# A change to a kernel

A Trainium2 kernel in raw Bass. Each change is traced through the code before it is run; then its result is given, and at the end why.

## The inputs

From the reference program:

~~~python
D_MODEL = 1024
BATCH = 1
SEQ = 512
DEPTH = 2
D_FF = 2816
EPS = 1e-6
FOURIER_GROUPS = 8
FOURIER_GROUP_DIM = 128
FOURIER_WIDTH = FOURIER_GROUPS * FOURIER_GROUP_DIM
DIL_PAIRS = ((128, 1), (512, 4), (2048, 16))
DIL_HEADS_PER_GROUP = 2
DIL_HEAD_DIM = 64
DIL_HEADS = DIL_HEADS_PER_GROUP * len(DIL_PAIRS)
DIL_WIDTH = DIL_HEADS * DIL_HEAD_DIM
DIL_OUT_WIDTH = DIL_HEADS_PER_GROUP * DIL_HEAD_DIM
DIFF_HEADS = 4
DIFF_HEAD_DIM = 64
DIFF_QK_WIDTH = DIFF_HEADS * 2 * DIFF_HEAD_DIM
DIFF_V_DIM = 2 * DIFF_HEAD_DIM
DIFF_V_WIDTH = DIFF_HEADS * DIFF_V_DIM
SUBLN_EPS = 1e-5
Q_BLOCK = 128
IN_WIDTH = FOURIER_WIDTH + 3 * DIL_WIDTH + 2 * DIFF_QK_WIDTH + DIFF_V_WIDTH
N_BRANCHES = 3
NUM_BUCKETS = 32
MAX_DISTANCE = 1024
N_BIAS_HEADS = DIL_HEADS + DIFF_HEADS
NEG_INF = -1e30
DEPTH_2 = 1
MEM_LEN = 256
ATTN_HEADS = 8
ATTN_KV_HEADS = 2
ATTN_HEAD_DIM = 64
ATTN_GROUP = ATTN_HEADS // ATTN_KV_HEADS
WINDOW = 128
ATTN_BLOCK = 128
ROPE_THETA = 10000.0
DN_HEADS = 4
def setup_inputs(seed=0):
    out = dict(first_inputs(seed))
    for name, value in second_inputs(seed + 1).items():
        if name != "x":
            out[name + "_2"] = value
    return out
def setup_inputs(seed=0):
    import zlib
    import numpy as np
    out = dict(_drawn_inputs(seed))
    spreads = {}
    factors = {'b_gate': 7.071,
     'g_dn_out_2': 4.432,
     'attn_sink_2': 8.0,
     'g_mix_post_2': 3.453,
     'g_cross_pre_2': 4.494,
     'g_mem_2': 2.917,
     'g_cross_post_2': 13.168,
     'g_ffn_pre_2': 11.047,
     'g_ffn_post_2': 22.847}
    for name, (base, spread) in spreads.items():
        noise = np.random.default_rng([zlib.crc32(name.encode()), seed]).standard_normal(out[name].shape)
        drawn = base * np.exp(spread * noise) if base else spread * noise
        out[name] = __import__('jax').numpy.asarray(drawn.astype(out[name].dtype))
    for name, factor in factors.items():
        out[name] = (out[name] * factor).astype(out[name].dtype)
    return out
~~~

## The kernel

This version passes the check below. Parts that the changes do not touch are left out, as marked.

~~~python
from contextlib import ExitStack, contextmanager
import numpy as np
import concourse.bass as bass
from concourse import mybir
F32 = mybir.dt.float32
F32R = mybir.dt.float32r
I32 = mybir.dt.int32
ALU = mybir.AluOpType
ACT = mybir.ActivationFunctionType
AX = mybir.AxisListType
ds = bass.ds
P = 128
S = 512
D = 1024
KT = D // P
# ... lines 16 to 19 left out
LAST_JOBS = 492
# ... lines 21 to 25 left out
class Count:
# ... lines 27 to 31 left out
    def now(self, key):
        value = self.n.get(key, self.first.get(key, 0))
        for reg, per in self.loops:
            if per.get(key, 0):
                value = reg * per[key] + value
        return value
    def up(self, key, by=1):
        self.n[key] = self.n.get(key, self.first.get(key, 0)) + by
        return by
    def next(self, key, by=1):
        self.up(key, by)
        return self.now(key)
    def take(self, key):
        value = self.now(key)
        self.up(key)
        return value
    @contextmanager
    def loop(self, eng, n, per):
        start = dict(self.n)
        if self.loops and self.carrier:
            eng.sem_inc(self.carrier, 1)
        with eng.Fori(0, n) as i:
            self.loops.append((i, per))
            yield i
            self.loops.pop()
        got = {k: v - start.get(k, self.first.get(k, 0)) for k, v in self.n.items()}
        got = {k: v for k, v in got.items() if v}
        assert got == {k: v for k, v in per.items() if v}, ("a loop's counts are", got, per)
        for k, v in got.items():
            self.n[k] += (n - 1) * v
LAYER_COLS = {"g_mix": 0, "g_ffn2": 8, "g_next": 16, "b_gate": 24, "subln": 48, "neg_lam": 49, "one_less": 50, "lam_init": 51, "g_square": 52}
LC = 60
TAIL = {n: 2 * LC + 8 * i for i, n in enumerate(
# ... lines 65 to 125 left out
    for kind, (at, size) in VEC.items():
# ... lines 127 to 131 left out
    for at, size in VEC.values():
# ... lines 133 to 167 left out
def build(nc, jobs, x_in, small_in, mem_in, pos_in, rel_in, lam_in, dft_in, hot_in, eye_in,
          window_in, chunk_in, swap_in, rows8_in, out):
    NJ = jobs.shape[0]
    with ExitStack() as ctx:
        def sb(name, shape, dt=F32):
            return ctx.enter_context(nc.sbuf_tensor(name, shape, dt))
        def sem(name):
            return ctx.enter_context(nc.semaphore(name))
        raw = sb("raw", [P, 2, KT * P])
        w_hi = sb("w_hi", [P, 2, KT * P], F32R)
        w_lo = sb("w_lo", [P, 2, KT * P], F32R)
        x = sb("x", [P, KT, S])
        u_hi = sb("u_hi", [P, KT, S], F32R)
        u_lo = sb("u_lo", [P, KT, S], F32R)
        m_hi = sb("m_hi", [P, KT, S], F32R)
        m_lo = sb("m_lo", [P, KT, S], F32R)
        T = sb("T", [P, 8, S])
        gr, sg, ur, hf, xsq, acc, std = (T[:, i] for i in range(7))
        rs = sb("rs", [P, S])
        ones = sb("ones", [P, P])
        pt = sb("pt", [P, 30, S])
# ... lines 189 to 198 left out
        eps = sb("eps", [P, 3])
        ex = sb("ex", [P, 7, S])
        banks = ctx.enter_context(nc.psum_tensor("ps", [P, 8, S], F32))
        ps = [banks[:, i] for i in range(8)]
        x_in_part = [sem(f"x_in_part{i}") for i in range(4)]
        raw_full = [[sem(f"raw_full{i}_half{half}") for half in range(2)] for i in range(2)]
        hi_done = [sem(f"hi_done{i}") for i in range(2)]
        job_half = [sem(f"job_half{i}") for i in range(2)]
        lo_done = [sem(f"lo_done{i}") for i in range(2)]
        job_done = [sem(f"job_done{i}") for i in range(2)]
        evac = [sem(f"evac{i}") for i in range(2)]
        names = """loaded setup_in mixer_in tile_squared par_ready vec_ready vec_stored tab_full silu_done h_done
            m_hi_done m_ready square_done acc_step u_hi_done u_ready stat_done std_done dve_step act_step
            out_done z_full z_act folded middle_full middle_copied pq_full q_copied y_done vt_full vt_done
            sc_full sc_free max_done exp_done prob_done tr_full tr_copied pv_full pv_copied ut_full
            ut_copied rows_full rows_copied mixw_exp mixw_done shares_stored shares_in oT_done total_done
            x_done tab2_in rope_full rope_done conv_done conv_silu rows_step gain_squared angles_ready
# ... lines 216 to 222 stand in the diff
         sc_full, sc_free, max_done, exp_done, prob_done, tr_full, tr_copied, pv_full, pv_copied, ut_full, ut_copied,
         rows_full, rows_copied, mixw_exp, mixw_done, shares_stored, shares_in, oT_done, total_done, x_done, tab2_in,
         rope_full, rope_done, conv_done, conv_silu, rows_step, gain_squared, angles_ready, tables_ready, tab3_in,
# ... lines 226 to 232 stand in the diff
        (rows_in, cross_full, chunk_terms, decay_done, next_ready, level_full, turn_copied, level_done, gates_done,
         values_ready, keys_ready, weights_ready, query_out, chunk_full, y_copied, outputs_done, state_done, rest_done) = [[sem(f"{n}{d}") for d in range(2)] for n in lane_names.split()]
        FIRST = {k + str(i): 1 for k in ("job", "slot", "half", "evac") for i in range(2)}
# ... lines 236 to 238 left out
        JOB = {f"{k}{s}": 1 for k in ("job", "evac") for s in range(2)}
        PJOB = {**JOB, "lo0": 2, "lo1": 2}
        AJOB = {**JOB, "raw0": 16, "raw1": 16, "slot0": 1, "slot1": 1, "half0": 1, "half1": 1}
        flat = pt[:, :, :].rearrange("p a n -> p (a n)")
        ident = eye[:, 0:P]
# ... lines 244 to 246 left out
        MIX_PART = 14
# ... lines 248 to 268 left out
        def tokens(r, row):
# ... lines 270 to 274 left out
        AQ, AK, AV, DQ, DK, DV, AB, DG, AO = 0, 4, 5, 6, 10, 14, 18, 19, 24
# ... lines 276 to 281 left out
        ktok = tabt[:, 0:4]
        chunk = tabt[:, 4:7].rearrange("p a n -> p (a n)")[:, 0:16 * P - 14 * 64]
        rows8 = pt[0:8, 28:30].rearrange("p a n -> p (a n)")
# ... lines 285 to 290 stand in the diff
        negative_g = stats[:, 160:192].rearrange("p (c r) -> p c r", c=4)
        key_gate = stats[:, 192:224].rearrange("p (c r) -> p c r", c=4)
        strip = stats[:, 256:268]
# ... lines 294 to 296 left out
        LANE = [[T[:, i] for i in range(7)], [pt[:, i] for i in range(6)] + [pt[:, 23]]]
# ... lines 298 to 310 left out
            return strip[:, 3 - h:11 - h]
        mem_squares = rs[:, :]
        beta_rows = T[0:8, 7]
# ... lines 314 to 320 stand in the diff
            i, j = f // 2, (f % 2) * 2 + t
            return pt[:, 24 + i, j * P:j * P + P]
        def value_bank(t, half):
# ... lines 324 to 330 left out
        CORNERS = (slice(0, 64), slice(64, 128))
# ... lines 332 to 365 left out
        FILL_BANK = (3, 6, 7, 3, 2, 3, 6, 7, 2, 3, 6, 7, 2, 3, 2, 6)
# ... lines 367 to 373 left out
        def _(sp):
# ... lines 375 to 377 left out
            def refill(i):
                for s in range(2):
                    for half in range(2):
                        w = half_of(half)
                        sp.wait_ge(lo_done[s], i * 2 + (half + 1))
                        sp.dma_start(raw[:, s, w], jobs[ds(i * 2 + s, 1), :, w].rearrange("o p n -> p (o n)")).then_inc(raw_full[s][half], 16)
            refill(0)
            refill(1)
            sp.wait_ge(vec_copied, 2)
            sp.dma_start(vec_dram, vec_sb).then_inc(vec_stored, 16)
            with sp.Fori(2, LANE_JOBS // 2) as i:
                refill(i)
            for d in range(2):
                sp.wait_ge(weights_ready[d], 4)
            with sp.Fori(LANE_JOBS // 2, NJ // 2) as i:
                refill(i)
            if NJ % 2:
                for half in range(2):
# ... lines 396 to 410 stand in the diff
                w = half_of(half)
                pool.tensor_tensor(w_lo[:, s, w], raw[:, s, w], w_hi[:, s, w].bitcast(F32), ALU.subtract).then_inc(lo_done[s], 1)
            for s in range(2):
                pool.sem_inc(lo_done[s], 2)
            def jobs_low(first, end):
                with pool.Fori(first, end) as i:
                    for s in range(2):
                        for half in range(2):
                            pool.wait_ge(hi_done[s], i * 2 + (half + 1))
                            low(s, half)
            def gates(d, s):
                g_row, ends = four(g_of[d]), decay_ends[d][s % 3]
                last = P - 1 if d == 0 else 0
# ... lines 424 to 490 left out
            for k in range(KT):
                if 1 <= k < 3:
                    pool.wait_ge(hi_done[0], CROSS_JOBS + k)
                    low(0, k - 1)
                pool.wait_ge(term_done, k + 1)
                pool.tensor_tensor(x[:, k], x[:, k], pt[:, k], ALU.add).then_inc(x_done, 1)
            for half in range(2):
                pool.wait_ge(hi_done[1], CROSS_JOBS + half + 1)
                low(1, half)
            jobs_low(CROSS_JOBS // 2 + 1, LAST_JOBS // 2)
# ... lines 501 to 516 stand in the diff
            for s in range(2):
                pe.sem_inc(job_done[s], 1)
                pe.sem_inc(job_half[s], 1)
            def job(s, hi, lo, ks=range(KT), ready=None, n=S, stat=False):
                pe.wait_ge(evac[s], c.take(f"evac{s}"))
                product(s, s, hi, lo, ks, ready, n, stat).then_inc(job_done[s], c.up(f"job{s}"))
                if stat is True:
                    statistic(n)
            def product(s, bank, hi, lo, ks, ready=None, n=S, stat=False):
                for k in ks:
                    if k in (0, KT // 2):
                        pe.wait_ge(lo_done[s], c.next(f"lo{s}"))
                    if ready:
                        pe.wait_ge(ready[0], ready[1] + (k + 1))
# ... lines 531 to 533 left out
                    last = pe.matmul(ps[bank][:, 0:n], w_hi[:, s, w], lo[:, k, 0:n], start=False, stop=k == ks[-1])
                    if k in (KT // 2 - 1, 0) and (k > 0 or KT // 2 - 1 not in ks) and k != ks[-1]:
                        last.then_inc(job_half[s], 1)
                    if stat == "tiles":
                        pe.wait_ge(tile_squared, c.next("tile_squared"))
# ... lines 539 to 542 left out
            def half_job(s, half, hi, lo, ready):
# ... lines 544 to 546 left out
                for k in range(half * KT // 2, (half + 1) * KT // 2):
# ... lines 548 to 552 left out
                    last = pe.matmul(ps[s][:, :], w_hi[:, s, w], lo[:, k], start=False, stop=k == KT - 1)
# ... lines 554 to 557 left out
            def part_of_job(s, hi, lo, ks, ready=None, n=KT):
                if 0 in ks:
                    pe.wait_ge(evac[s], c.take(f"evac{s}"))
                for k in ks:
                    if k in (0, KT // 2):
                        pe.wait_ge(lo_done[s], c.next(f"lo{s}"))
                    if ready:
                        pe.wait_ge(ready[0], ready[1] + (k + 1))
                    w = slice(k * P, k * P + P)
                    pe.matmul(ps[s][:, :], w_hi[:, s, w], hi[:, k], start=k == 0, stop=False)
                    pe.matmul(ps[s][:, :], w_lo[:, s, w], hi[:, k], start=False, stop=False)
                    last = pe.matmul(ps[s][:, :], w_hi[:, s, w], lo[:, k], start=False, stop=k == n - 1)
                    if k == KT // 2 - 1:
                        last.then_inc(job_half[s], 1)
                    if k == n - 1:
                        last.then_inc(job_done[s], c.up(f"job{s}"))
            def first_pair(hi, lo, n, ready):
                part_of_job(0, hi, lo, range(n - 1), ready, n)
# ... lines 576 to 581 stand in the diff
            def statistic_columns():
                pe.wait_ge(acc_step, c.next("acc", 8))
                for r in range(4):
                    mm = pe.matmul(ps[7][:, r:r + 1], acc[:, r * P:r * P + P], ones[:, 0:1], start=True, stop=True)
                mm.then_inc(stat_done, c.up("stat"))
            def rows_of_columns():
                for r in range(4):
# ... lines 589 to 608 stand in the diff
                    pe.wait_ge(z_act, c.take("z_act") - 1)
                    for part in range(4):
                        mm = pe.matmul(ps[2 + g % 2][:, part * P:part * P + P], pt[:, g, part * P:part * P + P],
                                       dft_c if part < 2 else dft_s, start=True, stop=True)
                    mm.then_inc(z_full, c.up("z_full"))
                def dilated_row(i):
                    if i >= 2:
                        pe.wait_ge(rows_copied, c.take("rows_copied"))
                    else:
                        c.up("rows_copied")
                    for r in range(4):
                        mm = pe.transpose(ps[6 if i == 1 else 7][0:2, r * P:r * P + P], (nmax if i < 3 else total)[:, i % 3, r], ident)
# ... lines 621 to 763 left out
            def mixers():
                ready = (u_ready, c.now("u"))
# ... lines 766 to 778 left out
                with c.loop(pe, 4, PJOB):
                    for s in range(2):
                        pe.wait_ge(evac[s], c.take(f"evac{s}"))
                        ready = (m_ready, c.now("m")) if s == 0 else None
# ... lines 783 to 793 left out
            def second():
                ready = (u_ready, c.now("u"))
# ... lines 796 to 828 left out
                with c.loop(pe, 2, PJOB):
                    job(0, m_hi, m_lo)
                    job(1, m_hi, m_lo)
                value_job(4)
                statistic_columns()
                value_job(5)
                rows_of_columns()
                value_job(6)
                value_job(7)
                m0 = c.now("m")
                c.up("m", 8)
# ... lines 840 to 861 stand in the diff
                    mm = pe.transpose(ps[6][:, r * P:r * P + P], pt[:, AV, r * P:r * P + P], ident)
                mm.then_inc(vt_full, c.up("vt_full"))
                part_of_job(0, u_hi, u_lo, range(4))
# ... lines 865 to 867 left out
                def scores(u):
                    j, r = divmod(u, 4)
                    pe.wait_ge(sc_free, c.take("sc_free"))
                    lo, hi = max(r - 1, 0) * P, min(r + 2, 4) * P
# ... lines 872 to 906 left out
            def key_products(i, other, ch):
                cs, bank = slice(ch * P, ch * P + P), four(ps[FILL_BANK[i]][:, :])
# ... lines 909 to 915 left out
            def delta_net():
# ... lines 917 to 937 left out
                for d in range(2):
                    cs = tokens_of(d, 0)
# ... lines 940 to 1124 left out
            def update(d, s, m):
# ... lines 1126 to 1128 left out
                if m < 6:
                    for t in range(2):
                        for p in range(2):
                            for b in range(2):
                                rows, at = CORNERS[p], (2 * b + t) * 64
# ... lines 1134 to 1209 left out
        def _(act):
# ... lines 1211 to 1215 left out
            def split(s, half):
                if half == 0:
                    act.wait_ge(raw_full[s][0], c.next(f"raw{s}", 16))
                    act.wait_ge(job_half[s], c.take(f"half{s}"))
                else:
                    act.wait_ge(raw_full[s][1], c.now(f"raw{s}"))
                    act.wait_ge(job_done[s], c.take(f"slot{s}"))
                act.activation(w_hi[:, s, half_of(half)], raw[:, s, half_of(half)], ACT.Copy).then_inc(hi_done[s], 1)
            def pump(s):
                split(s, 0)
                split(s, 1)
# ... lines 1227 to 1231 left out
                act.activation(xsq[:, 0:n], tile(x, k, n), ACT.Square, scale=weight).then_inc(square_done, c.up("square"))
                act.activation(tile(u_hi, k, n), tile(x, k, n), ACT.Copy, scale=gain).then_inc(u_hi_done, c.up("u_hi"))
# ... lines 1234 to 1236 left out
            def deviation_columns():
                act.wait_ge(stat_done, c.next("stat"))
                act.activation(std_columns, ps[7][:, 0:4], ACT.Sqrt, bias=eps[:, 0:1], scale=1.0 / D).then_inc(std_done, c.up("std"))
# ... lines 1240 to 1245 left out
                act.activation(tile(m_hi, k), hf if src is None else src, ACT.Copy).then_inc(m_hi_done, c.up("m_hi"))
# ... lines 1247 to 1253 left out
            def ffn(before, finish, pumped=False):
                for part, n in enumerate(FF_PARTS):
                    if part or not pumped:
                        pump(1)
                    if part == 0:
                        before()
                        deviation()
                    pump(0)
                    gate(gr, sg, 0, ACT.Silu)
                    with c.loop(act, n - 1, {**AJOB, "silu": 1, "h": 1, "m_hi": 1}) as i:
                        pump(1)
                        upper(i)
                        skip(1)
                        pump(0)
                        gate(gr, sg, 0, ACT.Silu)
                    c.up("m", n)
                    pump(1)
                    upper(n - 1)
                    skip(1)
                    pump(0)
                    if part < 2:
                        skip(0)
                        skip(1)
                        with c.loop(act, 3, AJOB):
                            pump(1)
                            pump(0)
                            skip(0)
                            skip(1)
                    else:
                        finish()
# ... lines 1284 to 1317 left out
                act.activation(tile(m_hi, g), T[:, 7 if g % 2 == 0 else 3], ACT.Copy).then_inc(m_hi_done, c.up("m_hi"))
# ... lines 1319 to 1394 left out
                    act.activation(tile(m_hi, 1 + h), ps[7 - h % 2][:, :], ACT.Copy, scale=subln).then_inc(m_hi_done, c.up("m_hi"))
# ... lines 1396 to 1448 left out
            def step(ins):
                ins.then_inc(act_step, c.up("act"))
                act.wait_ge(act_step, c.now("act"))
            def column(at, k):
                return small[:, at + k:at + k + 1] if isinstance(k, int) else small[:, ds(k + at, 1)]
# ... lines 1454 to 1459 left out
            def squares(s, k):
                c.up(f"job{s}")
                act.wait_ge(evac[s], c.next(f"evac{s}"))
                act.activation(xsq, tile(pt, k), ACT.Square).then_inc(square_done, c.up("square"))
            def pairs_with_squares(at):
                with c.loop(act, 4, {**AJOB, "square": 2}) as i:
                    pump(1)
                    squares(0, i * 2 + at)
                    pump(0)
                    squares(1, i * 2 + (at + 1))
            def last_squares():
                squares(0, 0)
                with c.loop(act, 2, {**AJOB, "square": 2}) as i:
                    pump(1)
                    squares(1, i * 2 + 1)
                    pump(0)
# ... lines 1476 to 1483 stand in the diff
                act.dma_start(window, window_in).then_inc(tab2_in, 16)
                act.dma_start(swap, swap_in).then_inc(tab2_in, 16)
# ... lines 1486 to 1520 left out
                for k in range(KT):
                    prepare_m(k)
                    if k in (2, 4):
                        split(1, k // 2 - 1)
# ... lines 1525 to 1528 left out
                skip(1)
                cross()
# ... lines 1531 to 1553 stand in the diff
                act.activation(T[:, k], x[:, k], ACT.Square).then_inc(tile_squared, 1)
            def memory_values():
                act.wait_ge(job_done[1], c.now("job1"))
                for t in range(2):
                    for half in range(2):
                        out = pt[:, 24 + 2 * half:26 + 2 * half, :].rearrange("p i (m t n) -> p i m t n", m=2, t=2)[:, :, :, t]
                        ins = act.activation(out, value_bank(t, half)[:, :].rearrange("p (i m n) -> p i m n", i=2, m=2), ACT.Copy,
                                             scale=rs_mem_columns[:, t:t + 1])
# ... lines 1562 to 1611 left out
            def delta_net():
                def turned_out(f):
                    act.wait_ge(ut_full, c.next("ut_full"))
                    act.activation(tile(m_hi, f), ps[7 - f % 2][:, :], ACT.Copy).then_inc(m_hi_done, c.up("m_hi"))
# ... lines 1616 to 1632 left out
                def values(d, s):
                    ch = chunk_of(d, s)
                    act.wait_ge(chunk_full[d], output_count(s - 1))
                    for h in range(4):
                        ins = act.activation(four(VALUES[d])[:, h], pt[:, DV + h, tokens_of(d, s)], ACT.Copy,
                                             scale=bcol[:, ch, 4 * d + h:4 * d + h + 1])
                    ins.then_inc(values_ready[d], 1)
                def keys(d, s):
                    act.wait_ge(decay_done[d], decay_count(s))
                    act.wait_ge(chunk_full[d], state_count(s - 1))
                    for h in range(4):
                        ins = act.activation(four(KEYS[d])[:, h], ktok[:, h, tokens_of(d, s)], ACT.Copy,
                                             scale=decay_ends[d][s % 3][:, h:h + 1])
# ... lines 1646 to 1794 left out
            def cross():
# ... lines 1796 to 1798 left out
                        act.activation(tile(u_hi, 2 * h + f), ps[5 + f][:, :], ACT.Copy).then_inc(u_hi_done, c.up("u_hi"))
                for h in range(4):
                    pump(1)
                    for q2 in range(2):
                        act.wait_ge(max_done, c.next("max"))
                        for q in range(2):
                            ins = act.activation(T[:, 0, q * 256:q * 256 + 256], ps[2][:, q * 256:q * 256 + 256], ACT.Exp, scale=0.0625,
                                                 bias=stats[:, 48 + q:49 + q], accum_out=stats[:, 52 + q:53 + q])
# ... lines 1807 to 1845 left out
        def _(dve):
# ... lines 1847 to 1860 left out
            def step(ins):
                ins.then_inc(dve_step, c.up("dve"))
                dve.wait_ge(dve_step, c.now("dve"))
# ... lines 1864 to 1867 left out
                dve.tensor_tensor(acc[:, 0:n], acc[:, 0:n], xsq[:, 0:n], ALU.add).then_inc(acc_step, c.up("acc"))
# ... lines 1869 to 1902 left out
            def ffn(gain):
                reciprocal_rms()
                for part, n in enumerate(FF_PARTS):
                    with c.loop(dve, n, {**JOB, "silu": 1, "h": 1, "m_hi": 1, "m": 1}) as i:
                        ff_tile(i)
                    if part < 2:
                        with c.loop(dve, 4, JOB) as i:
                            for s in range(2):
                                residual(s, i * 2 + s, 0.5)
                    else:
                        residual_tiles(0.5, gain)
# ... lines 1914 to 1951 left out
            def dilated(g):
# ... lines 1953 to 1959 left out
                for h in range(2):
# ... lines 1961 to 1963 left out
                    if g == 0:
                        dve.memset(l[:, 0:64], -1e30)
                        dve.memset(l[:, 960:1024], -1e30)
                        for r in range(4):
                            lo, hi = (64 if r == 0 else 0), (192 if r == 3 else 256)
# ... lines 1969 to 2008 left out
            def mix_step(i):
                g = (i + 1) // 2
                dst = pt[:, MIX_PART + (g > 0)]
# ... lines 2012 to 2086 left out
            def mixers():
# ... lines 2088 to 2112 left out
                for s in range(2):
                    dve.wait_ge(evac[s], c.now(f"evac{s}"))
                def merged(m):
# ... lines 2116 to 2119 left out
                    step(dve.tensor_tensor(std, xsq, tile(pt, m + YC), ALU.mult))
                    dve.tensor_tensor(hf, hf, std, ALU.add).then_inc(h_done, c.up("h"))
                    lower(m)
                merged(0)
                with c.loop(dve, 7, {**JOB, "silu": 2, "dve": 3, "h": 1, "m_hi": 1, "m": 1}) as m:
                    scaled(0, gr)
                    scaled(1, ur)
                    merged(m + 1)
# ... lines 2128 to 2137 stand in the diff
                dve.tensor_tensor(acc, acc, xsq, ALU.add).then_inc(acc_step, c.up("acc"))
            def normed_term(k, at, gain):
                return dve.scalar_tensor_tensor(out=pt[:, k + at], in0=pt[:, k + at], scalar=column(TAIL[gain], k), in1=rs_rows[:, :],
                                                op0=ALU.mult, op1=ALU.mult).then_inc(term_done, c.up("term"))
            def normed_input(k):
                dve.scalar_tensor_tensor(out=tile(x, k), in0=tile(x, k), scalar=column(TAIL["g_final"], k), in1=rs_first[:, :],
                                         op0=ALU.mult, op1=ALU.mult).then_inc(x_done, c.up("x"))
            def kept(s, k):
                dve.wait_ge(job_done[s], c.next(f"job{s}"))
                dve.tensor_copy(tile(pt, k), ps[s][:, :]).then_inc(evac[s], c.up(f"evac{s}"))
                add_squares()
            def mixed_outputs():
# ... lines 2150 to 2155 left out
                step(dve.reciprocal(rs_first[:, :], rs_first[:, :]))
                step(dve.memset(acc, 0.0))
# ... lines 2158 to 2161 left out
                for k in (4, 6):
                    pair(k)
                for s in range(2):
# ... lines 2165 to 2173 stand in the diff
                for r in range(4):
                    dve.tensor_scalar(rs[:, r * P:r * P + P], ident, rs_columns[:, r:r + 1], None, ALU.mult).then_inc(diag_done, c.up("diag"))
                dve.wait_ge(rs_full, c.next("rs_full"))
            def second():
# ... lines 2178 to 2193 left out
                def cross_input(k):
                    dve.wait_ge(u_hi_done, c.next("u_hi"))
                    dve.scalar_tensor_tensor(out=tile(m_lo, k), in0=tile(x, k), scalar=column(TAIL["g_cross_pre"], k),
                                             in1=tile(m_hi, k).bitcast(F32), op0=ALU.mult, op1=ALU.subtract).then_inc(m_ready, c.up("m"))
                rms_columns()
                for k in range(KT + 2):
                    if k < KT:
                        normed_term(k, 0, "g_mix_post")
                    if k >= 2:
                        cross_input(k - 2)
                reciprocal_rms()
                for s in range(2):
# ... lines 2206 to 2217 stand in the diff
                        ff_tile(i)
                    if part == 0:
                        with c.loop(dve, 4, JOB) as i:
                            for s in range(2):
                                dve.wait_ge(job_done[s], c.next(f"job{s}"))
                                dve.tensor_copy(tile(pt, i * 2 + s), ps[s][:, :]).then_inc(evac[s], c.up(f"evac{s}"))
# ... lines 2224 to 2241 stand in the diff
                step(dve.tensor_copy(ang, pos_i))
                step(dve.tensor_scalar(ang, ang, small[:, INV_FREQ:INV_FREQ + 1], None, ALU.mult))
                step(dve.tensor_scalar(k, ang, float(1 / (2 * np.pi)), ROUND, ALU.mult, ALU.add))
# ... lines 2245 to 2260 left out
            def window_attention():
# ... lines 2262 to 2304 left out
                def key_share(r):
                    cs = slice(r * P, r * P + P)
# ... lines 2307 to 2310 left out
                def sums_of(chunks):
                    for ch in chunks:
                        cs = slice(ch * P, ch * P + P)
# ... lines 2314 to 2351 left out
            def convolution(i):
                src, dst = pt[:, DQ + i], T[:, 6 + i % 2]
# ... lines 2354 to 2363 left out
            def delta_net():
# ... lines 2365 to 2368 left out
                def first_decays(d):
                    g_row = four((ps[2], ps[4])[d][:, :])
                    g, dk = gcol[:, chunk_of(d, 0), 4 * d:4 * d + 4], four(decay_of[d][0])
                    ends, last = decay_ends[d][0], P - 1 if d == 0 else 0
# ... lines 2373 to 2685 left out
~~~

## The check

Each version is built for the chip and then run in the instruction-level simulator with its race detector on. The run must end, and the outputs must be finite and agree with the reference within bounds. A version can fail by a data race, a semaphore race, a deadlock, NaN or inf, wrong values, a read of memory that it has not written, or a refusal by the build. The simulator fills memory that was never written with NaN and refuses most reads of bytes that still belong to an earlier tile.

## Change 1, to the kernel above

~~~diff
--- before.py
+++ after.py
@@ -216,7 +216,7 @@
             tables_ready tab3_in row_terms row_exps rows_stored pool_step vm_done diag_done rs_full
             inner_loops logits_ready lam_done vec_copied term_done x_added x_summed x_copied x_kept
             key_squared key_sums bc_full bc_read columns_ready fill_full fill_copied mem_loaded
-            input_squared input_added mem_squared mem_added query_norms"""
+            input_squared input_added mem_squared mem_added query_norms tokens_full tokens_kept"""
         (loaded, setup_in, mixer_in, tile_squared, par_ready, vec_ready, vec_stored, tab_full, silu_done, h_done,
          m_hi_done, m_ready, square_done, acc_step, u_hi_done, u_ready, stat_done, std_done, dve_step, act_step,
          out_done, z_full, z_act, folded, middle_full, middle_copied, pq_full, q_copied, y_done, vt_full, vt_done,
@@ -226,7 +226,7 @@
          row_terms, row_exps, rows_stored, pool_step, vm_done, diag_done, rs_full, inner_loops, logits_ready, lam_done,
          vec_copied, term_done, x_added, x_summed, x_copied, x_kept, key_squared, key_sums, bc_full, bc_read,
          columns_ready, fill_full, fill_copied, mem_loaded, input_squared, input_added, mem_squared, mem_added,
-         query_norms) = [sem(n) for n in names.split()]
+         query_norms, tokens_full, tokens_kept) = [sem(n) for n in names.split()]
         lane_names = """rows_in cross_full chunk_terms decay_done next_ready level_full turn_copied level_done
             gates_done values_ready keys_ready weights_ready query_out chunk_full y_copied outputs_done
             state_done rest_done"""
@@ -285,6 +285,7 @@
         neg_sink = stats[:, 400:408]
         std_columns, rs_columns = stats[:, 392:396], stats[:, 396:400]
         rs_rows = ps[2]
+        token_columns = ps[6]
         rs_mem_columns = stats[:, 408:410]
         gcol = stats[:, 96:128].rearrange("p (c r) -> p c r", c=4)
         bcol = stats[:, 128:160].rearrange("p (c r) -> p c r", c=4)
@@ -314,7 +315,15 @@
         g_rows = pt[0:8, AB]
         TILE_OF = (AK, AQ, AQ + 1, AQ + 2, AQ + 3, AV, DQ, DQ + 1)
         POOL_SUMS, PE_SUMS = (0, 2, 4, 6), (1, 3, 5)
-        sum_bank = {1: 3, 3: 4, 5: 5}
+        sum_bank = [{1: 7, 3: 0, 5: 1}, {1: 3, 3: 4, 5: 2}]
+        def sum_half(k, t):
+            return ps[sum_bank[t][k]][:, t * 256:t * 256 + 256]
+        def token_half(t):
+            return slice(t * 256, t * 256 + 256)
+        def half_bank(s, t):
+            return s + 3 * t
+        half_rows = [ps[2], ps[5]]
+        HALF_TILES = [(k, t) for t in range(2) for k in range(KT)]
         def inverse_sums(u):
             return stats[:, 56 + 2 * (u % 3):58 + 2 * (u % 3)]
         def vm(f, t):
@@ -396,15 +405,16 @@
                     w = half_of(half)
                     sp.wait_ge(lo_done[0], NJ // 2 * 2 + half + 1)
                     sp.dma_start(raw[:, 0, w], jobs[NJ - 1, :, w]).then_inc(raw_full[0][half], 16)
-            for k in range(KT):
-                if k in POOL_SUMS:
-                    sp.wait_ge(x_added, POOL_SUMS.index(k) + 1)
-                elif k in PE_SUMS:
-                    sp.wait_ge(x_copied, PE_SUMS.index(k) + 1)
-                else:
-                    sp.wait_ge(x_kept, 1)
-                sp.dma_start(out[:, k], x[:, k]).then_inc(out_done, 16)
-            sp.wait_ge(out_done, 16 * KT)
+            for t in range(2):
+                for k in range(KT):
+                    if k in POOL_SUMS:
+                        sp.wait_ge(x_added, 4 * t + POOL_SUMS.index(k) + 1)
+                    elif k in PE_SUMS:
+                        sp.wait_ge(x_copied, 3 * t + PE_SUMS.index(k) + 1)
+                    else:
+                        sp.wait_ge(x_kept, t + 1)
+                    sp.dma_start(out[:, k, token_half(t)], x[:, k, token_half(t)]).then_inc(out_done, 16)
+            sp.wait_ge(out_done, 32 * KT)
         @block.gpsimd
         def _(pool):
             def low(s, half):
@@ -501,16 +511,19 @@
             for half in range(2):
                 pool.wait_ge(hi_done[0], LAST_JOBS + half + 1)
                 low(0, half)
-            for k in range(KT):
-                pool.wait_ge(term_done, KT + k + 1)
-                pool.tensor_tensor(x[:, k], x[:, k], pt[:, 8 + k], ALU.add).then_inc(x_done, 1)
-            for half in range(2):
-                pool.wait_ge(hi_done[1], LAST_JOBS + half + 1)
-                low(1, half)
+            for n, (k, t) in enumerate(HALF_TILES):
+                pool.wait_ge(term_done, KT + n + 1)
+                cs = token_half(t)
+                pool.tensor_tensor(x[:, k, cs], x[:, k, cs], pt[:, 8 + k, cs], ALU.add).then_inc(x_done, 1)
+                if n in (3, 7):
+                    pool.wait_ge(hi_done[1], LAST_JOBS + n // 4 + 1)
+                    low(1, n // 4)
             jobs_low(LAST_JOBS // 2 + 1, NJ // 2)
-            for k in POOL_SUMS:
-                pool.wait_ge(term_done, 2 * KT + k + 1)
-                pool.tensor_tensor(x[:, k], x[:, k], pt[:, k], ALU.add).then_inc(x_added, 1)
+            for n, (k, t) in enumerate(HALF_TILES):
+                if k in POOL_SUMS:
+                    pool.wait_ge(term_done, 3 * KT + n + 1)
+                    cs = token_half(t)
+                    pool.tensor_tensor(x[:, k, cs], x[:, k, cs], pt[:, k, cs], ALU.add).then_inc(x_added, 1)
         @block.tensor
         def _(pe):
             c = Count(FIRST)
@@ -576,6 +589,48 @@
                 part_of_job(1, hi, lo, range(KT // 2), ready, n)
                 part_of_job(0, hi, lo, range(n - 1, n), ready, n)
                 part_of_job(1, hi, lo, range(KT // 2, n), ready, n)
+            def job_of_tokens(s, t, hi, lo, bank, ready=None, stat=False, between=None):
+                cs, out_half = token_half(t), ps[bank][:, token_half(t)]
+                if t == 0:
+                    pe.wait_ge(evac[s], c.take(f"evac{s}"))
+                for k in range(KT):
+                    if t == 0 and k in (0, KT // 2):
+                        pe.wait_ge(lo_done[s], c.next(f"lo{s}"))
+                    if ready:
+                        pe.wait_ge(ready[0], ready[1] + KT * t + k + 1)
+                    w = slice(k * P, k * P + P)
+                    pe.matmul(out_half, w_hi[:, s, w], hi[:, k, cs], start=k == 0, stop=False)
+                    pe.matmul(out_half, w_lo[:, s, w], hi[:, k, cs], start=False, stop=False)
+                    last = pe.matmul(out_half, w_hi[:, s, w], lo[:, k, cs], start=False, stop=k == KT - 1)
+                    if k == KT - 1:
+                        if t:
+                            last.then_inc(job_done[s], c.up(f"job{s}"))
+                        elif not ready:
+                            last.then_inc(tokens_full, 1)
+                    elif t == 1 and k == KT // 2 - 1:
+                        last.then_inc(job_half[s], 1)
+                    if stat:
+                        pe.wait_ge(tile_squared, c.next("tile_squared"))
+                        mm = pe.matmul(ps[7][:, cs], ones[:, :], T[:, k, cs], start=k == 0, stop=k == KT - 1)
+                        if t == 1 and k == KT - 1:
+                            mm.then_inc(stat_done, c.up("stat"))
+                    if between and between[0] == k:
+                        between[1](between[2])
+            def last_pair(hi, lo):
+                for s in range(2):
+                    job_of_tokens(s, 0, hi, lo, half_bank(s, 0))
+                job_of_tokens(0, 1, hi, lo, half_bank(0, 1), between=(5, columns_of_tokens, 0))
+                job_of_tokens(1, 1, hi, lo, half_bank(1, 1), between=(4, rows_of_tokens, 0))
+            def columns_of_tokens(t):
+                pe.wait_ge(acc_step, c.next("acc", 2 if t else 8))
+                for r in (2 * t, 2 * t + 1):
+                    mm = pe.matmul(token_columns[:, r:r + 1], acc[:, r * P:r * P + P], ones[:, 0:1], start=True, stop=True)
+                mm.then_inc(stat_done, c.up("stat"))
+            def rows_of_tokens(t):
+                for r in (2 * t, 2 * t + 1):
+                    pe.wait_ge(diag_done, c.next("diag"))
+                    mm = pe.matmul(half_rows[t][:, r * P:r * P + P], ones[:, :], rs[:, r * P:r * P + P], start=True, stop=True)
+                mm.then_inc(rs_full, c.up("rs_full"))
             def statistic(n=S):
                 pe.wait_ge(acc_step, c.next("acc", 8))
                 pe.matmul(ps[7][:, 0:n], ones[:, :], acc[:, 0:n], start=True, stop=True).then_inc(stat_done, c.up("stat"))
@@ -589,20 +644,27 @@
                     pe.wait_ge(diag_done, c.next("diag"))
                     mm = pe.matmul(rs_rows[:, r * P:r * P + P], ones[:, :], rs[:, r * P:r * P + P], start=True, stop=True)
                 mm.then_inc(rs_full, c.up("rs_full"))
-            def ffn(stat=True):
+            def ffn(by_tokens=False):
                 ready = (u_ready, c.now("u"))
-                c.up("u", 8)
+                c.up("u", 16 if by_tokens else 8)
                 for part, n in enumerate(FF_PARTS):
-                    if part == 0:
-                        job(0, u_hi, u_lo, ready=ready, stat=stat)
+                    if part == 0 and by_tokens:
+                        columns_of_tokens(1)
+                        for t in range(2):
+                            job_of_tokens(0, t, u_hi, u_lo, 0, ready, True, (3, rows_of_tokens, 1) if t == 0 else None)
+                            job_of_tokens(1, t, u_hi, u_lo, 1, ready)
+                    elif part == 0:
+                        job(0, u_hi, u_lo, ready=ready, stat=True)
                         job(1, u_hi, u_lo)
                     with c.loop(pe, n - (part == 0), PJOB):
                         job(0, u_hi, u_lo)
                         job(1, u_hi, u_lo)
                     first_pair(m_hi, m_lo, n, (m_ready, c.now("m")))
-                    with c.loop(pe, 3, PJOB):
+                    with c.loop(pe, 2 if by_tokens and part == 2 else 3, PJOB):
                         job(0, m_hi, m_lo, range(n))
                         job(1, m_hi, m_lo, range(n))
+                    if by_tokens and part == 2:
+                        last_pair(m_hi, m_lo)
                     c.up("m", n)
             def fourier():
                 def along_channels(g):
@@ -840,22 +902,28 @@
                 job(0, m_hi, m_lo, ready=(m_ready, m0), stat="tiles")
                 job(1, m_hi, m_lo)
                 cross()
-                with c.loop(pe, 3, PJOB):
+                with c.loop(pe, 2, PJOB):
                     job(0, u_hi, u_lo)
                     job(1, u_hi, u_lo)
-                statistic_columns()
-                rows_of_columns()
-                ffn("tiles")
-                def old(k):
-                    pe.matmul(ps[sum_bank[k]][:, :], ident, x[:, k], start=True, stop=False)
-                old(1)
-                old(3)
-                statistic_columns()
-                old(5)
-                rows_of_columns()
+                last_pair(u_hi, u_lo)
+                ffn(by_tokens=True)
+                def old(k, t):
+                    pe.matmul(sum_half(k, t), ident, x[:, k, token_half(t)], start=True, stop=False)
+                def summed(k, t):
+                    pe.wait_ge(term_done, (3 + t) * KT + k + 1)
+                    pe.matmul(sum_half(k, t), ident, pt[:, k, token_half(t)], start=False, stop=True).then_inc(x_summed, 1)
+                pe.wait_ge(tokens_kept, 4)
                 for k in PE_SUMS:
-                    pe.wait_ge(term_done, 2 * KT + k + 1)
-                    pe.matmul(ps[sum_bank[k]][:, :], ident, pt[:, k], start=False, stop=True).then_inc(x_summed, 1)
+                    old(k, 0)
+                columns_of_tokens(1)
+                for k in PE_SUMS:
+                    summed(k, 0)
+                rows_of_tokens(1)
+                pe.wait_ge(term_done, 4 * KT)
+                for k in PE_SUMS:
+                    old(k, 1)
+                for k in PE_SUMS:
+                    summed(k, 1)
             def window_attention():
                 pe.wait_ge(vt_done, c.take("vt_done"))
                 for r in range(4):
@@ -1476,8 +1544,22 @@
                     squares(0, i * 2 + 2)
                 pump(1)
                 squares(1, 5)
-                squares(0, 6)
-                squares(1, 7)
+                for s in range(2):
+                    squares_of_tokens(s, 6 + s, 0)
+                deviation_of_tokens(0)
+                for s in range(2):
+                    squares_of_tokens(s, 6 + s, 1)
+            def squares_of_tokens(s, k, t):
+                if t == 0:
+                    act.wait_ge(tokens_kept, c.next("kept"))
+                else:
+                    c.up(f"job{s}")
+                    act.wait_ge(evac[s], c.next(f"evac{s}"))
+                act.activation(xsq[:, token_half(t)], pt[:, k, token_half(t)], ACT.Square).then_inc(square_done, c.up("square"))
+            def deviation_of_tokens(t):
+                act.wait_ge(stat_done, c.next("stat"))
+                cs = slice(2 * t, 2 * t + 2)
+                act.activation(std_columns[:, cs], token_columns[:, cs], ACT.Sqrt, bias=eps[:, 0:1], scale=1.0 / D).then_inc(std_done, c.up("std"))
             def second():
                 c.up("u", U_BEFORE)
                 c.up("acc", ACC_BEFORE)
@@ -1531,23 +1613,35 @@
                 squares(0, 8)
                 pump(0)
                 squares(1, 9)
-                with c.loop(act, 3, {**AJOB, "square": 2}) as i:
+                with c.loop(act, 2, {**AJOB, "square": 2}) as i:
                     pump(1)
                     squares(0, i * 2 + 10)
                     pump(0)
                     squares(1, i * 2 + 11)
-                deviation_columns()
-                for k in range(KT):
-                    prepare_tile(k, "g_ffn_pre")
-                ffn(lambda: None, last_squares)
-                deviation_columns()
-                for n, k in enumerate(PE_SUMS):
+                pump(1)
+                for s in range(2):
+                    squares_of_tokens(s, 14 + s, 0)
+                split(0, 0)
+                deviation_of_tokens(0)
+                split(0, 1)
+                squares_of_tokens(0, 14, 1)
+                split(1, 0)
+                squares_of_tokens(1, 15, 1)
+                for n, (k, t) in enumerate(HALF_TILES):
+                    prepare_tokens(k, t, "g_ffn_pre")
+                    if n == 1:
+                        deviation_of_tokens(1)
+                        split(1, 1)
+                ffn(lambda: None, last_squares, pumped=True)
+                deviation_of_tokens(1)
+                for n, (k, t) in enumerate([(k, t) for t in range(2) for k in PE_SUMS]):
                     act.wait_ge(x_summed, n + 1)
-                    act.activation(x[:, k], ps[sum_bank[k]][:, :], ACT.Copy).then_inc(x_copied, 1)
-            def prepare_tile(k, gain):
+                    act.activation(x[:, k, token_half(t)], sum_half(k, t), ACT.Copy).then_inc(x_copied, 1)
+            def prepare_tokens(k, t, gain):
+                cs = token_half(t)
                 act.wait_ge(x_done, c.next("x"))
-                act.activation(u_hi[:, k], x[:, k], ACT.Copy, scale=column(TAIL[gain], k)).then_inc(u_hi_done, c.up("u_hi"))
-                act.activation(T[:, k], x[:, k], ACT.Square).then_inc(tile_squared, 1)
+                act.activation(u_hi[:, k, cs], x[:, k, cs], ACT.Copy, scale=column(TAIL[gain], k)).then_inc(u_hi_done, c.up("u_hi"))
+                act.activation(T[:, k, cs], x[:, k, cs], ACT.Square).then_inc(tile_squared, 1)
             def prepare_m(k):
                 act.wait_ge(x_done, c.next("x"))
                 act.activation(m_hi[:, k], x[:, k], ACT.Copy, scale=column(TAIL["g_cross_pre"], k)).then_inc(u_hi_done, c.up("u_hi"))
@@ -2128,10 +2222,51 @@
                 residual_tiles(1.0, LAYER_COLS["g_ffn2"])
             def column(at, k):
                 return small[:, at + k:at + k + 1] if isinstance(k, int) else small[:, ds(k + at, 1)]
-            def lower_tile(k, gain):
+            def lower_tokens(k, t, gain):
+                cs = token_half(t)
                 dve.wait_ge(u_hi_done, c.next("u_hi"))
-                dve.scalar_tensor_tensor(out=u_lo[:, k], in0=x[:, k], scalar=column(TAIL[gain], k), in1=u_hi[:, k].bitcast(F32),
+                dve.scalar_tensor_tensor(out=u_lo[:, k, cs], in0=x[:, k, cs], scalar=column(TAIL[gain], k), in1=u_hi[:, k, cs].bitcast(F32),
                                          op0=ALU.mult, op1=ALU.subtract).then_inc(u_ready, c.up("u"))
+            def term_of_tokens(k, t, at, gain):
+                cs = token_half(t)
+                dve.scalar_tensor_tensor(out=pt[:, k + at, cs], in0=pt[:, k + at, cs], scalar=column(TAIL[gain], k), in1=half_rows[t][:, cs],
+                                         op0=ALU.mult, op1=ALU.mult).then_inc(term_done, c.up("term"))
+            def keep_tokens(s, t, dst, added):
+                cs, kept_half = token_half(t), ps[half_bank(s, t)][:, token_half(t)]
+                if t == 0:
+                    dve.wait_ge(tokens_full, c.next("tokens"))
+                else:
+                    dve.wait_ge(job_done[s], c.next(f"job{s}"))
+                if added:
+                    ins = dve.tensor_tensor(dst[:, cs], dst[:, cs], kept_half, ALU.add)
+                else:
+                    ins = dve.tensor_copy(dst[:, cs], kept_half)
+                if t == 0:
+                    ins.then_inc(tokens_kept, c.up("kept"))
+                else:
+                    ins.then_inc(evac[s], c.up(f"evac{s}"))
+            def add_token_squares(t):
+                dve.wait_ge(square_done, c.next("square"))
+                dve.wait_ge(acc_step, c.now("acc"))
+                cs = token_half(t)
+                dve.tensor_tensor(acc[:, cs], acc[:, cs], xsq[:, cs], ALU.add).then_inc(acc_step, c.up("acc"))
+            def rms_of_tokens(t):
+                dve.wait_ge(std_done, c.next("std"))
+                step(dve.reciprocal(rs_columns[:, 2 * t:2 * t + 2], std_columns[:, 2 * t:2 * t + 2]))
+                for r in (2 * t, 2 * t + 1):
+                    dve.tensor_scalar(rs[:, r * P:r * P + P], ident, rs_columns[:, r:r + 1], None, ALU.mult).then_inc(diag_done, c.up("diag"))
+            def last_pair(at, added, gain):
+                for s in range(2):
+                    keep_tokens(s, 0, pt[:, at + 6 + s], added)
+                    add_token_squares(0)
+                rms_of_tokens(0)
+                keep_tokens(0, 1, pt[:, at + 6], added)
+                add_token_squares(1)
+                dve.wait_ge(rs_full, c.next("rs_full"))
+                term_of_tokens(0, 0, at, gain)
+                keep_tokens(1, 1, pt[:, at + 7], added)
+                term_of_tokens(1, 0, at, gain)
+                add_token_squares(1)
             def add_squares():
                 dve.wait_ge(square_done, c.next("square"))
                 dve.wait_ge(acc_step, c.now("acc"))
@@ -2165,9 +2300,10 @@
                     c.up(f"job{s}", 2)
             def cross_outputs():
                 step(dve.memset(acc, 0.0))
-                with c.loop(dve, 4, {**JOB, "square": 2, "acc": 2}) as i:
+                with c.loop(dve, 3, {**JOB, "square": 2, "acc": 2}) as i:
                     for s in range(2):
                         kept(s, i * 2 + (s + 8))
+                last_pair(8, False, "g_cross_post")
             def rms_columns():
                 dve.wait_ge(std_done, c.next("std"))
                 step(dve.reciprocal(rs_columns, std_columns))
@@ -2206,12 +2342,14 @@
                     scaled(s, pt[:, s])
                 cross()
                 cross_outputs()
-                rms_columns()
-                for k in range(KT + 2):
-                    if k < KT:
-                        normed_term(k, 8, "g_cross_post")
-                    if k >= 2:
-                        lower_tile(k - 2, "g_ffn_pre")
+                for n in range(2, len(HALF_TILES) + 2):
+                    if n < len(HALF_TILES):
+                        if n == KT:
+                            dve.wait_ge(rs_full, c.next("rs_full"))
+                        term_of_tokens(*HALF_TILES[n], 8, "g_cross_post")
+                    lower_tokens(*HALF_TILES[n - 2], "g_ffn_pre")
+                    if n == 4:
+                        rms_of_tokens(1)
                 reciprocal_rms()
                 for part, n in enumerate(FF_PARTS):
                     with c.loop(dve, n, {**JOB, "silu": 1, "h": 1, "m_hi": 1, "m": 1}) as i:
@@ -2224,18 +2362,26 @@
                     if part == 2:
                         step(dve.memset(acc, 0.0))
                     if part:
-                        with c.loop(dve, 4, JOB if part == 1 else {**JOB, "square": 2, "acc": 2}) as i:
+                        with c.loop(dve, 5 - part, JOB if part == 1 else {**JOB, "square": 2, "acc": 2}) as i:
                             for s in range(2):
                                 dve.wait_ge(job_done[s], c.next(f"job{s}"))
                                 dst = tile(pt, i * 2 + s)
                                 dve.tensor_tensor(dst, dst, ps[s][:, :], ALU.add).then_inc(evac[s], c.up(f"evac{s}"))
                                 if part == 2:
                                     add_squares()
-                rms_columns()
-                for k in range(KT):
-                    normed_term(k, 0, "g_ffn_post")
-                dve.wait_ge(term_done, c.now("term"))
-                dve.tensor_tensor(x[:, KT - 1], x[:, KT - 1], pt[:, KT - 1], ALU.add).then_inc(x_kept, 1)
+                last_pair(0, True, "g_ffn_post")
+                for n, (k, t) in enumerate(HALF_TILES):
+                    if n < 2:
+                        continue
+                    if n == KT:
+                        dve.wait_ge(rs_full, c.next("rs_full"))
+                    term_of_tokens(k, t, 0, "g_ffn_post")
+                    if n == 4:
+                        rms_of_tokens(1)
+                    if k == KT - 1:
+                        cs = token_half(t)
+                        dve.wait_ge(term_done, c.now("term"))
+                        dve.tensor_tensor(x[:, k, cs], x[:, k, cs], pt[:, k, cs], ALU.add).then_inc(x_kept, 1)
             def angles():
                 ang, k, a, b = T[:, 0], T[:, 1], T[:, 2], T[:, 3]
                 dve.wait_ge(tab2_in, 64)
~~~

### Trace

**Step 1. Hunks in order.**
- Names: two semaphores, `tokens_full` and `tokens_kept`, appended to both lists.
- Views: `token_columns = ps[6]`; `half_rows` are banks 2 and 5; `half_bank(s, t)` gives 0, 1, 3, 4; `sum_bank` is indexed by half, {7,0,1} and {3,4,2}.
- SP: 16 half-tile stores, `out_done` to 256.
- Pool: 16 half adds on `x_done`, `low(1, ·)` after n=3 and n=7, 8 half adds on `x_added`.
- PE: `job_of_tokens`, `last_pair`, `columns_of_tokens`, `rows_of_tokens`; `ffn(by_tokens)`; new tail.
- ACT: half squares, half deviations, rearranged splits, `prepare_tokens`.
- DVE: half keeps, terms, squares and rms; loops shortened to 3.

**Step 2. Do the PSUM groups clobber each other?** `job_of_tokens` opens with `start=k == 0` and closes at k=7. In `ffn`, bank 0 holds half 0, then half 1. The second start clears the bank's written bits, not its data, as the Trainium skill's PSUM page says. Half 0 is already closed, so nothing more accumulates on it. The same holds for bank 7's statistic halves, for the pieces of `rows_of_tokens`, and for the columns of bank 6. In the tail, `old(k, 0)` leaves groups open in banks 7, 0, 1 while `columns_of_tokens(1)` uses bank 6; `rows_of_tokens(1)`, after the half-0 sums, uses bank 5. Disjoint banks, so the open sums survive.

**Step 3. Bank conflicts in `last_pair`.** PE writes bank 0, bank 1, bank 3, bank 4 in turn. DVE reads bank 0 after `tokens_full` 1 and bank 1 after 2, while PE is in 1 or 3. It reads bank 3 after `job_done[0]`, with PE in 4 and 2. ACT reads bank 6 columns 0:2 after `stat_done`. PE returns to bank 6 only in `columns_of_tokens(1)`, behind the two half-1 adds, which DVE issues after `rms_of_tokens(0)` waits on `std_done`. Bank 0 in the next ffn needs `evac[0]`, raised by `keep_tokens(0, 1)`, later on DVE than both half-0 keeps. PE's and DVE's uses of banks 3 to 6 inside `cross()` are left out; the output projection's jobs follow it.

**Step 4. Are the counts equal?** The accumulator gets 3×2 full adds plus two half-0 adds, eight, then two more. PE waits `c.next("acc", 2 if t else 8)`: 8, then 10 above the base. Statistics on PE: columns 0, columns 1, ffn, columns 0, columns 1; ACT consumes the same five and DVE takes five `std_done`. Each `rms_of_tokens` raises `diag` by 2, and each `rows_of_tokens` takes 2. Ffn raises `u` by 16, and job halves wait for `ready[1] + KT * t + k + 1`, up to 16, matching `HALF_TILES`. `tile_squared` has 16 rises and 16 waits. Tokens run 1, 2 in cross and 3, 4 in ffn; ffn's first jobs carry `ready`, so `elif not ready` skips the increment there.

**Step 5. Term counts.** Mix gives 8, cross 16, thus 24 = 3·KT. Pool's cross adds wait for `KT + n + 1`, n=0..15, i.e. 9..24. Final half 0 gives 25..32, half 1 gives 33..40. `summed(5, 1)` waits for 38, tile 5 of half 1. Pool's `3 * KT + n + 1` agrees. SP waits `4 * t + index + 1`, `3 * t + index + 1`, and `t + 1`; each is raised in that same order.

**Step 6. Weight slots.** Old ACT order: three times pump 1, pump 0, then ffn's pump 1. New: two trips, `pump(1)`, the two slot-0 halves, the two slot-1 halves, with `pumped=True`. The totals match. `split(0, 0)` overwrites `w_hi` half 0 after `job_half[0]`. Does PE still need it for the other half of the tokens? That increment sits under `elif t == 1 and k == KT // 2 - 1`, after both uses. Half 1 waits for `job_done`, raised only at t=1.

**Step 7. Deadlock around the cross pair.** PE job (0,1) raises `job_half[0]` at k=3, then waits for acc 8 at k=5. ACT has issued both half-0 squares, passes `split(0, 0)`, then needs stat, which arrives after k=5. `split(0, 1)` follows `job_done[0]`. PE job (1,1) raises `job_half[1]` at k=3 and stops at k=4 for diag. DVE's `rms_of_tokens(0)` needs only std. `keep_tokens(0, 1)` opens ACT's next square; `rs_full` comes from k=4; `keep_tokens(1, 1)` follows. No cycle.

**Step 8. Deadlock around ffn's start.** Pool first does `low(0, ·)`, whose splits ACT has already issued, then adds 0 to 3. ACT prepares 0 and 1, waits for columns 1 (acc 10, available), and splits slot 1. Pool after n=3 needs 493 and after n=7 needs 494; both are reached. DVE at n=4 lowers tile 2, then runs `rms_of_tokens(1)`. PE at k=3 needs u 4, given at DVE n=5, then diag, already given. DVE at n=8 waits for `rs_full`, raised just after k=3. PE's job (1,0) needs `low(1, 1)`, which needs the term of n=7, before DVE's block. A middle trip, n=12, needs `x_done` for tile (2,1); its term was issued at n=10.

**Step 9. Aliases in `T`.** `xsq` is `T[:, 4]` and `acc` is `T[:, 5]`. `prepare_tokens(5, 0)` writes acc columns 0:256. Columns 1 read only 256:512, and half 0 was consumed before the first std. Half-1 writes to tiles 4 and 5 come after `deviation_of_tokens(1)`, hence after that read and DVE's last xsq read. `u_hi` is overwritten only after `evac[1]`, so after the last matmul of the cross pair. `rs` is rewritten by `reciprocal_rms` after the statistic, which PE issues after rows 1.

**Step 10. DVE's own dependencies.** Each square add waits for `acc_step`. Tile 6 or 7 kept at half 1 is scaled at n=14 or 15, with the `step` in `rms_of_tokens(1)` between. The last add on tile 7 waits for `term_done`. The second half square of slot 1 waits for `evac[1]`, which DVE raises after consuming the first xsq.

**Step 11. The tail.** PE waits `tokens_kept` 4 before writing banks 0 and 1. Old half 1 goes to banks 3, 4, 2: bank 2 is read by half-0 terms, closed by `pe.wait_ge(term_done, 4 * KT)`, and the keeps of banks 3 and 4 precede term (1,0) on DVE. `rows_of_tokens(1)` follows the half-0 sums, which need 30; DVE gives 30 at n=5 and waits for `rs_full` only at n=8. ACT copies banks 7, 0, 1 meanwhile. Stores and x updates touch separate halves.

**Step 12. Legality and leftovers.** Matmuls have 256, 128 or 1 columns inside one bank, and Pool has no PSUM operand. DVE takes one PSUM tensor per instruction. The removed `prepare_tile` and `lower_tile` have no caller in the printed lines; the left-out ones cannot be checked.

**Step 13. Weighing.** No fault was met. The riskiest new access is `old(k, 1)` into bank 2, whose other half DVE reads; the wait for `4 * KT` closes it. Remaining doubt lies in the unseen bank users in `cross()` and unseen callers. The forecast is a pass.

Verdict before the run: it passes the check (chance of passing: 84 in 100).

### Result

The version passed the check. It also gave the right result on a Trainium2 chip.

## Why change 1 passed

A near version failed with a data race:

~~~text
PsumBankConflict: PSUM bank conflict (core 0): PE WRITE(ps) and the earlier DVE READ(ps) both use PSUM bank 0, partitions 0-31, and nothing orders them: the earlier instruction is DVE instruction #2081 and engine PE is only synchronized with DVE instructions through #2079.
Prior Instruction I-15241 : DVE TensorCopy wait:S[tokens_full]>=1 out=[dt.float32@pt_set+7168:[[15360, 128], [1, 256]]] in=[dt.float32@ps_set:[[4096, 128], [1, 256]]]  update:S[tokens_kept]++1
[cut]
~~~

From that version to this one (the hunks that bear on the fault; 4 others are left out):

~~~diff
--- before.py
+++ after.py
@@ -316,7 +316,12 @@
         TILE_OF = (AK, AQ, AQ + 1, AQ + 2, AQ + 3, AV, DQ, DQ + 1)
         POOL_SUMS, PE_SUMS = (0, 2, 4, 6), (1, 3, 5)
-        sum_bank = {1: 3, 3: 4, 5: 5}
+        sum_bank = [{1: 7, 3: 0, 5: 1}, {1: 3, 3: 4, 5: 2}]
+        def sum_half(k, t):
+            return ps[sum_bank[t][k]][:, t * 256:t * 256 + 256]
         def token_half(t):
             return slice(t * 256, t * 256 + 256)
+        def half_bank(s, t):
+            return s + 3 * t
+        half_rows = [ps[2], ps[5]]
         HALF_TILES = [(k, t) for t in range(2) for k in range(KT)]
         def inverse_sums(u):
@@ -585,6 +590,6 @@
                 part_of_job(0, hi, lo, range(n - 1, n), ready, n)
                 part_of_job(1, hi, lo, range(KT // 2, n), ready, n)
-            def job_of_tokens(s, t, hi, lo, ready=None, stat=False, between=None):
-                cs = token_half(t)
+            def job_of_tokens(s, t, hi, lo, bank, ready=None, stat=False, between=None):
+                cs, out_half = token_half(t), ps[bank][:, token_half(t)]
                 if t == 0:
                     pe.wait_ge(evac[s], c.take(f"evac{s}"))
@@ -595,12 +600,12 @@
                         pe.wait_ge(ready[0], ready[1] + KT * t + k + 1)
                     w = slice(k * P, k * P + P)
-                    pe.matmul(ps[s][:, cs], w_hi[:, s, w], hi[:, k, cs], start=k == 0, stop=False)
-                    pe.matmul(ps[s][:, cs], w_lo[:, s, w], hi[:, k, cs], start=False, stop=False)
-                    last = pe.matmul(ps[s][:, cs], w_hi[:, s, w], lo[:, k, cs], start=False, stop=k == KT - 1)
+                    pe.matmul(out_half, w_hi[:, s, w], hi[:, k, cs], start=k == 0, stop=False)
+                    pe.matmul(out_half, w_lo[:, s, w], hi[:, k, cs], start=False, stop=False)
+                    last = pe.matmul(out_half, w_hi[:, s, w], lo[:, k, cs], start=False, stop=k == KT - 1)
                     if k == KT - 1:
-                        if t == 0:
+                        if t:
+                            last.then_inc(job_done[s], c.up(f"job{s}"))
+                        elif not ready:
                             last.then_inc(tokens_full, 1)
-                        else:
-                            last.then_inc(job_done[s], c.up(f"job{s}"))
                     elif t == 1 and k == KT // 2 - 1:
                         last.then_inc(job_half[s], 1)
@@ -614,7 +619,7 @@
             def last_pair(hi, lo):
                 for s in range(2):
-                    job_of_tokens(s, 0, hi, lo)
-                job_of_tokens(0, 1, hi, lo, between=(5, columns_of_tokens, 0))
-                job_of_tokens(1, 1, hi, lo, between=(4, rows_of_tokens, 0))
+                    job_of_tokens(s, 0, hi, lo, half_bank(s, 0))
+                job_of_tokens(0, 1, hi, lo, half_bank(0, 1), between=(5, columns_of_tokens, 0))
+                job_of_tokens(1, 1, hi, lo, half_bank(1, 1), between=(4, rows_of_tokens, 0))
             def columns_of_tokens(t):
                 pe.wait_ge(acc_step, c.next("acc", 2 if t else 8))
@@ -647,6 +652,6 @@
                         columns_of_tokens(1)
                         for t in range(2):
-                            job_of_tokens(0, t, u_hi, u_lo, ready, True, (3, rows_of_tokens, 1) if t == 0 else None)
-                            job_of_tokens(1, t, u_hi, u_lo)
+                            job_of_tokens(0, t, u_hi, u_lo, 0, ready, True, (3, rows_of_tokens, 1) if t == 0 else None)
+                            job_of_tokens(1, t, u_hi, u_lo, 1, ready)
                     elif part == 0:
                         job(0, u_hi, u_lo, ready=ready, stat=True)
@@ -2223,8 +2230,8 @@
             def term_of_tokens(k, t, at, gain):
                 cs = token_half(t)
-                dve.scalar_tensor_tensor(out=pt[:, k + at, cs], in0=pt[:, k + at, cs], scalar=column(TAIL[gain], k), in1=rs_rows[:, cs],
+                dve.scalar_tensor_tensor(out=pt[:, k + at, cs], in0=pt[:, k + at, cs], scalar=column(TAIL[gain], k), in1=half_rows[t][:, cs],
                                          op0=ALU.mult, op1=ALU.mult).then_inc(term_done, c.up("term"))
             def keep_tokens(s, t, dst, added):
-                cs = token_half(t)
+                cs, kept_half = token_half(t), ps[half_bank(s, t)][:, token_half(t)]
                 if t == 0:
                     dve.wait_ge(tokens_full, c.next("tokens"))
@@ -2232,7 +2239,7 @@
                     dve.wait_ge(job_done[s], c.next(f"job{s}"))
                 if added:
-                    ins = dve.tensor_tensor(dst[:, cs], dst[:, cs], ps[s][:, cs], ALU.add)
+                    ins = dve.tensor_tensor(dst[:, cs], dst[:, cs], kept_half, ALU.add)
                 else:
-                    ins = dve.tensor_copy(dst[:, cs], ps[s][:, cs])
+                    ins = dve.tensor_copy(dst[:, cs], kept_half)
                 if t == 0:
                     ins.then_inc(tokens_kept, c.up("kept"))
~~~

The easiest place to break is the half-0 keep. DVE copies bank 0 after `tokens_full` reaches 1, while PE goes on to the second half of the tokens. `job_of_tokens` waits for `evac[s]` only when `t == 0`, so job (0, 1) starts with no wait for a DVE read; its first is the `acc_step` wait after k=5. What keeps this legal is `return s + 3 * t`. The four groups of `last_pair` lie in banks 0, 1, 3 and 4, and `keep_tokens` reads the same `half_bank(s, t)`.

The near version wrote `ps[s][:, cs]` for both halves. Its message names the DVE TensorCopy that waits for `tokens_full` at 1 and reads 256 columns of bank 0 into `pt` offset 7168, which is tile 14, half 0. The PE instruction is not printed. It is likely the first matmul of `job_of_tokens(0, 1, ...)`, writing columns 256 to 511 of that bank. The columns are disjoint, but the message's rule is by bank and partitions. The PSUM page agrees: disjoint columns of one bank and quadrant still collide.

In ffn's first jobs both halves stay in banks 0 and 1, with no DVE read between them. Ffn takes bank 0 again only after `evac[0]`, which DVE raises after both half-0 keeps.

The trace in hindsight. The forecast was right. Step 3 decided it: it walked PE through banks 0, 1, 3 and 4 against the DVE reads and closed the return to bank 0 with `evac[0]`. The recount agrees: `acc` 8 then 10, terms 25 to 40, Pool's waits at 493 and 494, `summed(5, 1)` at 38. Step 9 rested on left-out lines for `reciprocal_rms`, and steps 3 and 12 left the earlier bank users in `cross()` and unseen callers open. The simulator pass settles these for the checker, and the chip run gave the right result. The near version's pair was never named as a risk, though the bank walk covers it.

To carry over. When a PSUM group is split into column halves so that one half can be read early, check that the matmuls of the other half go to another bank or wait for that read; disjoint columns of one bank and quadrant do not suffice.
